# A change to a kernel

A Trainium2 kernel in raw Bass. Each change is traced through the code before it is run; then its result is given, and at the end why.

## The inputs

From the reference program:

~~~python
D_MODEL = 1024
BATCH = 1
SEQ = 512
DEPTH = 1
GRID_W = 64
CTX_LEN = 256
N_MIXERS = 4
D_FF = 4 * D_MODEL
N_MOD = 6
EPS = 1e-6
CONV_W = 3
HG_HEAD_DIM = 128
HG_HEADS = D_MODEL // HG_HEAD_DIM
HG_CHUNK = 32
S5_GROUP = 16
S5_GROUPS = D_MODEL // S5_GROUP
S5_STATE = 64
S5_DT_MIN = 1e-3
S5_DT_MAX = 1e-1
NA_HEADS = 16
NA_HEAD_DIM = D_MODEL // NA_HEADS
NA_ROWS = 8
NA_COLS = 16
NA_STRIP = 2 * NA_COLS
DEPTH_2 = 2
N_ATTN_HEADS = 8
HEAD_DIM = D_MODEL // 16
ATTN_DIM = N_ATTN_HEADS * HEAD_DIM
Q_BLOCK = 128
FORGET_BIAS_MEAN = 3.0
POOL_WINDOWS = (2, 4, 8, 16)
N_POOL_GROUPS = len(POOL_WINDOWS)
POOL_GROUP_DIM = D_MODEL // 8
POOL_DIM = N_POOL_GROUPS * POOL_GROUP_DIM
EVEN_IN_DIM = 3 * ATTN_DIM + N_ATTN_HEADS + POOL_DIM
EVEN_MIX_DIM = ATTN_DIM + POOL_DIM
CONV_DIM = D_MODEL
CONV_WIDTH = 31
D_FF_2 = 2816
FFN_CONV_WIDTH = 3
N_EVEN = (DEPTH_2 + 1) // 2
N_ODD = DEPTH_2 // 2
_drawn_inputs = setup_inputs
def setup_inputs(seed=0):
    out = dict(first_inputs(seed))
    for name, value in second_inputs(seed + 1).items():
        if name != "x":
            out[name + "_2"] = value
    return out
def setup_inputs(seed=0):
    import zlib
    import numpy as np
    out = dict(_drawn_inputs(seed))
    spreads = {}
    factors = {'norm_gains': 3.136,
     'even_q_norm_g_2': 6.268,
     'even_k_norm_g_2': 4.957,
     'odd_dw_b_2': 3.386,
     'odd_ln_b_2': 6.951,
     'ffn_conv_b_2': 3.341,
     'odd_norm_g_2': 3.405,
     'odd_ln_g_2': 3.218}
    for name, (base, spread) in spreads.items():
        noise = np.random.default_rng([zlib.crc32(name.encode()), seed]).standard_normal(out[name].shape)
        drawn = base * np.exp(spread * noise) if base else spread * noise
        out[name] = jnp.asarray(drawn.astype(out[name].dtype))
    for name, factor in factors.items():
        out[name] = (out[name] * factor).astype(out[name].dtype)
    return out
~~~

## The kernel

This version passes the check below. Parts that the changes do not touch are left out, as marked.

~~~python
from contextlib import ExitStack
import concourse.bass as bass
from concourse import mybir
F32 = mybir.dt.float32
F32R = mybir.dt.float32r
ALU = mybir.AluOpType
ACT = mybir.ActivationFunctionType
AX = mybir.AxisListType
ds = bass.ds
P = 128
T = 512
TB = T // P
D = 1024
DC = D // P
F1 = 4 * D
F2 = 2816
NG = F2 // P
HEADS, DH = 8, 64
WINDOWS = (2, 4, 8, 16)
WINDOW_STEPS = sum(w.bit_length() - 1 + w - 1 for w in WINDOWS)
TAPS = 31
PADU = TAPS - 1
TAPS_PE = (0, 3, 4, 4, 4, 5, 8, 12)
TAPS_ADD = (10, 10, 10, 10, 10, 10, 10, 9)
TAPS_DVE = tuple(TAPS - a - b for a, b in zip(TAPS_PE, TAPS_ADD))
RING = 6
POOL_SUMS = 4
EPS = 1e-6
UW = 256
MASKED = 1e30
LN_EXP, SILU, SIGMOID = "natural_log_exp_and_others", "silu_and_others", "sigmoid_and_others"
U_SCIN, U_SCOUT, U_MLP = 0, 12, 16
U_EVEN = U_MLP + 32
U_EOUT = U_EVEN + 8
U_PW1 = U_EOUT + 4 + 34
U_PW2 = U_PW1 + 8
U_FFN = (U_EOUT + 4, U_PW2 + 4)
U_END = U_FFN[1] + 34
GROUPS = ((0, 4, 8), (4, 4, 8), (8, 3, 6))
ROWS, TILE_ROWS = {}, []
for _names in ([("ada_b", 48), ("gains", 32), ("sc_conv", 24), ("c", 8)],
               [("even_norm", 8), ("odd_norm", 8), ("dw_b", 8), ("ln_g", 8), ("ln_b", 8),
                ("ffn_norm", 16), ("pool_scale", 4), ("q_g", 1), ("k_g", 1)],
               [("dw_w0", 124)], [("dw_w1", 124)],
               [("fw00", 44), ("fw01", 44)], [("fw02", 44), ("fb0", 44)],
               [("fw10", 44), ("fw11", 44)], [("fw12", 44), ("fb1", 44)]):
    _row = 0
    for _name, _n in _names:
        ROWS[_name] = (len(TILE_ROWS), _row)
        _row += _n
    TILE_ROWS.append(_row)
VT = len(TILE_ROWS)
TILE_COL = [sum(TILE_ROWS[:t]) for t in range(VT)]
S_EPS, S_BF, S_CS, S_MOD, S_DUMP = 0, 1, 2, 10, 58
S_MN, S_RS, S_RR = 112, 120, 128
S_GS0, S_MG0, S_GS1, S_MG1, S_Q8 = 66, 74, 82, 90, 98
ST_X0, ST_Y0, ST_X1, ST_Y1, ST_X2, ST_F0, ST_X3, ST_F1 = range(8)
def summed(a):
    return (a // 2 + 1, (a + 1) // 2) if a < 8 else (a - 3, 4)
def window_mods(u):
    first = 8 + u + (u + 2) // 3
    return range(first, first + (2 if u % 3 == 0 else 1))
def scaled_tap(n, k):
    return sum(TAPS_ADD[:n]) + k
def added_tap(n, k):
    return scaled_tap(n, k) - n - 1
def program(nc, i, out):
    ctx = ExitStack()
    with ctx:
        base = (nc.sbuf_base + 63) // 64 * 64
        def at(name, kib, shape, dt=F32):
            return nc.alloc_sbuf_tensor_at(name, shape, dt, offset=base + int(kib * 1024))
        def sem(name):
            return ctx.enter_context(nc.semaphore(name))
        X = at("X", 0, [P, DC, T])
        XH = at("XH", 16, [P, DC, T], F32R)
        XL = at("XL", 32, [P, DC, T], F32R)
        OT = at("OT", 16, [P, TB, T])
        PS = at("PS", 24, [P, 4, T])
        HH = at("HH", 48, [P, 8, T], F32R)
        HL = at("HL", 64, [P, 8, T], F32R)
        VROW = at("VROW", 48, [P, VT, P])
        CR = at("CR", 48, [97, HEADS, T])
        UP = at("UP", 64, [P, 4, 16 + T])
        PA = at("PA", 72.5, [P, 2, 16 + T])
        RAW = at("RAW", 80, [P, 2, 8, UW])
        WH = at("WH", 96, [P, 2, 8, UW], F32R)
        WL = at("WL", 112, [P, 2, 8, UW], F32R)
        Y = at("Y", 128, [P, DC, T])
        XROW = at("XROW", 128, [P, TB, D])
        QK = at("QK", 128, [P, 8, T])
        UPAD = at("UPAD", 128, [P, DC, PADU + T])
        VCOL = at("VCOL", 145, [P, sum(TILE_ROWS)])
        MACC = at("MACC", 148.5, [P, 6 * D])
        SQT = at("SQT", 148.5, [P, 8, T])
        V = at("V", 164.5, [P, TB, T])
        CV = at("CV", 148.5, [P, DC, T])
        ARAW = at("ARAW", 172.5, [P, 2, 8, UW])
        FRAW = at("FRAW", 172.5, [P, 8, P])
        FH = at("FH", 176.5, [P, 8, P], F32R)
        FL = at("FL", 180.5, [P, 8, P], F32R)
        DG = at("DG", 172.5, [P, 2, max(TAPS_PE), P])
        PIVOT = at("PIVOT", 186.5, [P, T])
        CP = at("CP", 48, [P, 8, T])
        PRD = at("PRD", 64, [P, RING, T])
        SQS = at("SQS", 76, [P, T])
        WP = at("WP", 184.5, [P, 4, P])
        QS = at("QS", 172.5, [97, 2, T])
        KS = at("KS", 176.5, [97, 2, T])
        PR = at("PR", 180.5, [P, 2, T])
        PT = at("PT", 188.5, [P, 2, T])
        TA = at("TA", 188.5, [P, 2, T])
        TF = at("TF", 192.5, [P, 2, T])
        CA = at("CA", 188.5, [8, 2, 256 + T])
        ZP = at("ZP", 196.5, [P, 2, 2 + T])
        R = at("R", 200.75, [P, T])
        SQ = at("SQ", 202.75, [P, T])
        IDENT = at("IDENT", 204.75, [P, P])
        ONES = at("ONES", 205.25, [P, P])
        BD = at("BD", 205.75, [P, P])
        MASK = at("MASK", 206.25, [P, P])
        small = at("small", 206.75, [P, 136])
        PS_ = ctx.enter_context(nc.psum_tensor("PSUM", [P, 8, T], F32))
        ST_BANK, COL_BANK = 4, 5
        S_BANKS = (2, 3, 6, 7)
        TURN_BANKS, LAST_BANKS = (6, 7, 4, 5), (2, 3, 6, 7)
        TAP_BANKS, SUM_BANK, SQUARE_BANK = ((4, 5), (6, 7)), 4, 5
        def col(name, k=0, n=1):
            t, r = ROWS[name]
            return VCOL[:, ds(k + (TILE_COL[t] + r), n)] if not isinstance(k, int) else \
                VCOL[:, TILE_COL[t] + r + k:TILE_COL[t] + r + k + n]
        def sc_(k, n=1):
            return small[:, k:k + n]
        s_raw = [sem("unit_loaded_even"), sem("unit_loaded_odd")]
        s_gate = [sem("gate_columns_loaded_even"), sem("gate_columns_loaded_odd")]
# ... lines 136 to 143 left out
        s_ar = [sem("mod_weights_even"), sem("mod_weights_odd")]
        s_ad, s_as, s_ap = sem("mod_unit_summed"), sem("mod_step"), sem("mod_unit_multiplied")
        s_ac = sem("mod_columns")
        s_xu, s_sqr, s_sqa = sem("chunk_to_square"), sem("chunk_squared"), sem("square_sum_step")
        s_ss, s_ln, s_r = sem("channel_sum"), sem("ln_of_sum"), sem("rms_ready")
        sp_t, sp_y, sp_h = sem("split_scaled"), sem("split_shifted"), sem("split_hi")
        s_pn = sem("postnorm_scaled")
        c_z, c_t, c_y, c_g, c_h = (sem("gconv_" + x) for x in ("cv", "centre", "taps", "gated", "hi"))
        m_r, m_f, m_h = (sem("mlp_" + x) for x in ("relu", "squared", "hi"))
        f_z, f_t, f_y, f_s, f_p, f_h = (sem("ffn_" + x) for x in ("z", "centre", "taps", "silu", "product", "hi"))
        s_fw, s_fh, s_fl, s_f = sem("forget_w"), sem("forget_w_hi"), sem("forget_w_lo"), sem("forget_logits")
        e_f, e_a, e_c, e_cr = sem("logit_biased"), sem("logit_act"), sem("cumsum_step"), sem("decay_rows")
        e_q, e_sq, s_hn, e_ln, e_r = (sem("qk_" + x) for x in ("chunk", "squared", "head_sum", "ln", "rms"))
        e_u, e_w = sem("pool_input"), sem("window_step")
        s_wp, e_mx, s_pm, e_ph = sem("pool_w"), sem("pool_mixed"), sem("pool_product"), sem("pool_hi")
        a_qk, a_row = sem("head_qk"), sem("head_decay_rows")
        a_s, a_min, a_e, a_rr = (sem("attn_" + x) for x in ("scores", "min", "exp", "recip"))
        a_t, a_tc, a_o, a_oe = (sem("attn_" + x) for x in ("turned", "copied", "out", "out_copied"))
        a_ot, a_h = sem("attn_out_turned"), sem("attn_out_hi")
        g_s, g_u, g_v, g_o, g_d, g_m = (sem("conf_" + x) for x in
                                        ("sigmoid", "input", "tap", "scaled_sum_added", "diagonals", "taps_pe"))
        g_p, g_a, g_x, g_z, g_n, g_c, g_k = (sem("conf_" + x) for x in
                                             ("scaled_taps", "scaled_taps_added", "chunk", "first_chunks_centred",
                                              "first_mean", "first_mean_copied", "minus_mean_weights"))
        n_q, n_s, n_p, n_b, n_1 = (sem("ln_" + x) for x in
                                   ("square", "sums_pe", "sums_pool", "squares_pool", "channel_sum"))
        n_d, n_v, n_l, n_r = (sem("ln_" + x) for x in ("mean_squared", "variance", "ln", "rsqrt"))
        n_c, n_t, n_a, n_h = (sem("ln_" + x) for x in ("centred", "scaled", "silu", "hi"))
        s_zero = sem("pads_cleared")
        s_yt, s_out = sem("out_turned"), sem("out_stored")
        s_yc, s_yr, s_ya = sem("turned_columns_copied"), sem("last_rows_multiplied"), sem("last_rows_added")
        block = ctx.enter_context(nc.Block())
        def wview(name, layer=0):
            return i[name][layer].rearrange("(k p) n -> p k n", p=P)
        @block.sync
        def _(sp):
            def load(u, j, w, c0, k0=0, kn=8):
                if not (isinstance(u, int) and u < 2):
                    sp.wait_ge(s_lo, u * 2 - 2)
                sp.dma_start(RAW[:, j, 0:kn, :], w[:, k0:k0 + kn, ds(c0, UW)]).then_inc(s_raw[j], 16)
            def load_mod(a):
                if a in (3, 5, 7, 9):
                    sp.wait_ge(s_ap, summed(a - 2)[1])
                elif a >= 2:
                    sp.wait_ge(s_ad, summed(a - 2)[0])
                sp.dma_start(ARAW[:, a % 2], ada[:, :, a * UW:a * UW + UW]).then_inc(s_ar[a % 2], 16)
            ada = wview("ada_w")
            x_rows = i["x"][0].rearrange("(b p) d -> p b d", p=P)
            def rows(name, ap, n):
                t, r = ROWS[name]
                sp.dma_start(VROW[r:r + n, t, :], ap).then_inc(s_vin if t else s_vin0, 16)
            def r128(ap):
                return ap.rearrange("(r p) -> r p", p=P)
            rows("c", r128(i["c"][0]), 8)
            rows("ada_b", r128(i["ada_b"][0]), 48)
# ... lines 199 to 215 left out
            dw = i["odd_dw_w_2"][0].rearrange("g (r p) -> (g r) p", p=P)
            rows("dw_w0", dw[0:124], 124)
            rows("dw_w1", dw[124:248], 124)
            for layer in range(2):
                for tap in range(3):
                    rows(f"fw{layer}{tap}", r128(i["ffn_conv_w_2"][layer, tap]), 2 * NG)
                rows(f"fb{layer}", r128(i["ffn_conv_b_2"][layer]), 2 * NG)
            sp.dma_start(small[0:8, S_BF:S_BF + 1], i["even_b_f_2"].rearrange("a h -> h a")).then_inc(s_vin2, 16)
# ... lines 224 to 265 left out
            def feed_forward(layer):
                up, down = wview("ffn_w_up_2", layer), wview("ffn_w_down_2", layer)
                u = U_FFN[layer]
                for first, steps, kn in GROUPS:
                    with sp.Fori(0, steps) as it:
                        load(it * 2 + u, 0, up, it * UW + first * UW)
                        load(it * 2 + (u + 1), 1, up, it * UW + (F2 + first * UW))
                    u += 2 * steps
                    with sp.Fori(0, 2) as it:
                        for j in range(2):
                            load(it * 2 + (u + j), j, down, it * (2 * UW) + j * UW, 2 * first, kn)
                    u += 4
# ... lines 278 to 297 left out
        def _(pool):
# ... lines 299 to 315 left out
            pool.wait_ge(e_u, 4)
            pool.wait_ge(s_mm, U_EVEN + 8)
            step = 0
            for g, w in enumerate(WINDOWS):
                src, have = UP[:, g, :], 1
                while have < w:
                    last = 2 * have == w
                    lo = 16 if last else 2 * have - 1
                    dst = PS[:, g, :] if last else PA[:, step % 2, lo:]
                    if step:
                        pool.wait_ge(e_w, step)
                    pool.tensor_tensor(dst, src[:, lo:], src[:, lo - have:16 + T - have], ALU.add).then_inc(e_w, 1)
                    src, have, step = PA[:, step % 2, :], 2 * have, step + 1
            for g, w in enumerate(WINDOWS):
                for t in range(w - 1):
                    pool.wait_ge(e_w, step)
                    pool.tensor_scalar(PS[:, g, t:t + 1], PS[:, g, t:t + 1], float(w) / (t + 1), 0.0,
                                       ALU.mult, ALU.add).then_inc(e_w, 1)
                    step += 1
            pool.wait_ge(a_s, 8 * (HEADS // 2))
            pool.memset(MASK[:, :], -1.0 / P).then_inc(g_k, 1)
            def add_scaled(n):
                for k in range(1, TAPS_ADD[n]):
                    before = added_tap(n, k)
                    pool.wait_ge(g_p, scaled_tap(n, k) + 1)
                    if before:
                        pool.wait_ge(g_a, before)
                    pool.tensor_tensor(CP[:, n, :], CP[:, n, :], PRD[:, before % RING, :], ALU.add).then_inc(g_a, 1)
            def add_sums(n):
                pool.wait_ge(g_x, n + 1)
                pool.wait_ge(n_p, n - 1)
                pool.tensor_tensor(SQ[:, :], SQ[:, :], CV[:, n, :], ALU.add).then_inc(n_p, 1)
                pool.wait_ge(n_q, n + 1)
                pool.wait_ge(n_b, n - 1)
                pool.tensor_tensor(SQS[:, :], SQS[:, :], TA[:, n % 2, :], ALU.add).then_inc(n_b, 1)
            for n in range(4):
                add_scaled(n)
            pool.wait_ge(g_x, 2)
            pool.wait_ge(g_c, 1)
            pool.tensor_tensor(CP[:, 0, :], CV[:, 0, :], PIVOT[:, :], ALU.add).then_inc(g_z, 1)
            pool.tensor_tensor(CV[:, 1, :], CV[:, 1, :], PIVOT[:, :], ALU.add).then_inc(g_z, 1)
            add_scaled(4)
            pool.wait_ge(g_z, 2)
            pool.tensor_tensor(SQ[:, :], CP[:, 0, :], CV[:, 1, :], ALU.add).then_inc(n_p, 1)
            pool.wait_ge(n_q, 2)
            pool.tensor_tensor(SQS[:, :], TA[:, 0, :], TA[:, 1, :], ALU.add).then_inc(n_b, 1)
            add_scaled(5)
            add_sums(2)
            add_sums(3)
            add_scaled(6)
            add_sums(4)
            add_scaled(7)
        @block.scalar
        def _(act):
            def hi_half(u, j, half, kn=8):
                if half == 0:
                    if not (isinstance(u, int) and u < 2):
                        act.wait_ge(s_mm, u - 1)
                    act.wait_ge(s_raw[j], (u - j) * 8 + 16)
                    if isinstance(u, int) and U_PW1 <= u < U_PW2:
                        act.wait_ge(s_gate[j], (u - U_PW1 - j) * 8 + 16)
                a, b = (0, 4) if half == 0 else (4, kn)
                act.activation(WH[:, j, a:b, :], RAW[:, j, a:b, :], ACT.Copy).then_inc(s_hi, 1)
            def prep_late(u):
                hi_half(u, 1, 0)
                hi_half(u, 1, 1)
            def square(stat, m, src):
                q = 8 * stat + m
                act.wait_ge(s_xu, q + 1)
                if m_at_least(m, 2):
                    act.wait_ge(s_sqa, m + (9 * stat))
                act.activation(TF[:, m % 2 if isinstance(m, int) else 0, :], src, ACT.Square).then_inc(s_sqr, 1)
            def m_at_least(m, n):
                return not isinstance(m, int) or m >= n
            def rms(stat, scale):
                act.wait_ge(s_ss, stat + 1)
                act.activation(R[:, :], PS_[:, ST_BANK, :], ACT.Ln, bias=sc_(S_EPS), scale=scale).then_inc(s_ln, 1)
                act.wait_ge(s_ln, stat + 1)
                act.activation(R[:, :], R[:, :], ACT.Exp, scale=-0.5).then_inc(s_r, 1)
            def split_shift(m, gs, sh):
                for c in range(DC):
                    act.wait_ge(sp_t, 8 * m + c + 1)
                    act.activation(TF[:, c % 2, :], TA[:, c % 2, :], ACT.Identity, scale=sc_(gs + c),
                                   bias=sc_(sh + c)).then_inc(sp_y, 1)
                    act.wait_ge(sp_y, 8 * m + c + 1)
                    act.activation(XH[:, c, :], TF[:, c % 2, :], ACT.Copy).then_inc(sp_h, 1)
            def split(m, gain, k):
                for c in range(DC):
                    act.wait_ge(sp_t, 8 * m + c + 1)
                    act.activation(XH[:, c, :], TA[:, c % 2, :], ACT.Copy, scale=col(gain, k + c)).then_inc(sp_h, 1)
            act.wait_ge(s_ve, 1)
            act.activation(sc_(S_CS, 8), col("c", 0, 8), ACT.Silu).then_inc(s_cs, 1)
            act.preload_act_table_set(LN_EXP)
            for c in range(DC):
# ... lines 410 to 417 left out
            for u in range(12):
                hi_half(u + 2, u % 2, 0)
                step = u // 3
                if u % 3 == 1:
                    for c in range(2):
                        n = 2 * step + c
                        act.wait_ge(c_z, n + 1)
                        act.activation(TA[:, c, :], ZP[:, c, 1:T + 1], ACT.Copy, scale=col("sc_conv", 8 + n)
                                       ).then_inc(c_t, 1)
                hi_half(u + 2, u % 2, 1)
                if u % 3 == 2:
                    for c in range(2):
                        n = 2 * step + c
                        act.wait_ge(c_g, n + 1)
                        act.activation(HH[:, n, :], TA[:, c, :], ACT.Copy).then_inc(c_h, 1)
            for u in range(12, 16):
                if u < 15:
# ... lines 435 to 445 left out
            for g in range(4):
                with act.Fori(0, 2) as it:
                    for j in range(2):
# ... lines 449 to 454 left out
                        for c in range(2):
                            act.wait_ge(m_f, it * 4 + (8 * g + 2 * j + c + 1))
                            act.activation(HH[:, ds(it * 4 + (2 * j + c), 1), :], TF[:, c:c + 1, :], ACT.Copy
                                           ).then_inc(m_h, 1)
                if g < 3:
# ... lines 460 to 475 left out
            act.wait_ge(s_fw, 16)
            act.activation(FH[:, :, :], FRAW[:, :, :], ACT.Copy).then_inc(s_fh, 1)
            split(2, "even_norm", 0)
            prep_late(U_EVEN + 1)
            act.wait_ge(e_f, 1)
            act.activation(CA[:, 0, 0:T], CA[:, 1, 0:T], ACT.Abs).then_inc(e_a, 1)
            act.wait_ge(e_a, 1)
            act.activation(CA[:, 0, 0:T], CA[:, 0, 0:T], ACT.Exp, scale=-1.0).then_inc(e_a, 1)
            act.wait_ge(e_a, 2)
            act.activation(CA[:, 0, 0:T], CA[:, 0, 0:T], ACT.Ln, bias=ONES[0:8, 0:1]).then_inc(e_a, 1)
            for u in range(U_EVEN, U_EVEN + 8):
# ... lines 487 to 493 left out
                else:
# ... lines 495 to 501 left out
                    for n in (n0, n0 + 1):
                        act.wait_ge(e_ln, n + 1)
                        act.activation(SQT[:, n, :], SQT[:, n, :], ACT.Exp, scale=-0.5).then_inc(e_r, 1)
            with act.Fori(0, HEADS // 2) as pair:
                for h in range(2):
                    act.wait_ge(e_cr, 32)
                    act.wait_ge(a_qk, pair * 4 + (2 * h + 2))
                    act.activation(QS[64:65, h:h + 1, :], CR[64:65, ds(pair * 2 + h, 1), :], ACT.Copy).then_inc(a_row, 1)
                    act.activation(KS[96:97, h:h + 1, :], CR[96:97, ds(pair * 2 + h, 1), :], ACT.Copy).then_inc(a_row, 1)
                for s in range(10):
                    if s < 8:
                        n = (s % 4 + 1) * P
                        act.wait_ge(a_min, pair * 8 + (s + 1))
                        if s >= 2:
                            act.wait_ge(a_t, pair * 8 + (s - 1))
                        act.activation(PR[:, s % 2, 0:n], PS_[:, S_BANKS[s % 4], 0:n], ACT.Exp, scale=-1.0,
                                       bias=sc_(S_MN + s), accum_out=sc_(S_RS + s)).then_inc(a_e, 1)
                    if s >= 2:
                        k, n = s - 2, ((s - 2) % 4 + 1) * P
                        act.wait_ge(a_t, pair * 8 + (k + 1))
                        if k >= 2:
                            act.wait_ge(a_o, pair * 8 + (k - 1))
                        act.activation(PT[:, k % 2, 0:n], PS_[:, 4 + k % 2, 0:n], ACT.Copy).then_inc(a_tc, 1)
            for c in range(4):
                act.wait_ge(a_ot, 16)
                act.activation(XH[:, c, :], PS_[:, c, :], ACT.Copy).then_inc(a_h, 1)
            for g in range(4):
                act.wait_ge(s_pm, g + 1)
                act.activation(XH[:, 4 + g, :], PS_[:, 4 + g, :], ACT.Copy, scale=col("pool_scale", g)).then_inc(e_ph, 1)
            for u in range(U_EOUT, U_EOUT + 4):
                if u < U_EOUT + 3:
# ... lines 533 to 538 left out
            def turned_copy(nth, n):
                b = nth % 2 * 2
                act.wait_ge(s_yt, nth + 1)
                act.activation(XROW[:, b:b + 2, n * UW:n * UW + UW],
                               PS_[:, TURN_BANKS[nth % 4], :].rearrange("p (b n) -> p b n", b=2), ACT.Copy
                               ).then_inc(s_yc, 1)
            def feed_forward(layer, next_stat):
# ... lines 546 to 548 left out
                for first, steps, kn in GROUPS:
                    with act.Fori(0, steps) as it:
                        for j, half in ((0, 0), (1, NG)):
                            hi_half(it * 2 + (u + 2 + j), j, 0)
                            for c in range(2):
# ... lines 554 to 557 left out
                                act.activation(TA[:, c, :], ZP[:, c, 2:T + 2], ACT.Identity,
                                               scale=col(f"fw{layer}2", it * 2 + (half + 2 * first + c)),
                                               bias=col(f"fb{layer}", it * 2 + (half + 2 * first + c))).then_inc(f_t, 1)
                            hi_half(it * 2 + (u + 2 + j), j, 1)
                            for c in range(2):
# ... lines 563 to 565 left out
                                else:
                                    act.wait_ge(f_p, it * 2 + (t0 // 2 + 2 * first + c + 1))
                                    act.activation(HH[:, ds(it * 2 + c, 1), :], TF[:, c:c + 1, :], ACT.Copy).then_inc(f_h, 1)
                    u += 2 * steps
                    last = first + steps == 11
# ... lines 571 to 575 left out
                    else:
# ... lines 577 to 580 left out
                                turned_copy(half, 3)
                        for v in range(u, u + 4):
                            if v + 2 < U_END and not (next_stat is not None and v == u + 3):
                                hi_half(v + 2, v % 2, 0)
                                hi_half(v + 2, v % 2, 1)
                            if next_stat is not None:
                                for c in range(2):
                                    n = 2 * (v - u) + c
                                    square(next_stat, n, X[:, n, :])
                    u += 4
            split(3, "ffn_norm", 0)
            prep_late(U_FFN[0] + 1)
            feed_forward(0, ST_X3)
            rms(ST_X3, 1.0 / D)
            split(4, "odd_norm", 0)
            prep_late(U_PW1 + 1)
            def square_chunk(n):
                if n < 2:
                    act.wait_ge(g_z, n + 1)
                else:
                    act.wait_ge(g_x, n + 1)
                    if n <= POOL_SUMS:
                        act.wait_ge(n_b, n - 1 if n > 2 else 1)
                    elif n == POOL_SUMS + 1:
                        act.wait_ge(n_b, POOL_SUMS - 1)
                    else:
                        act.wait_ge(n_s, n - POOL_SUMS - 2)
                act.activation(TA[:, n % 2, :], CV[:, n, :] if n else CP[:, 0, :], ACT.Square).then_inc(n_q, 1)
            act.preload_act_table_set(SIGMOID)
            for n in range(DC):
                j = n % 2
                act.wait_ge(s_mm, U_PW1 + n + 1)
                if n >= 2:
                    act.wait_ge(g_u, n - 1)
                act.activation(TF[:, j, :], PS_[:, 2 * j + 1, :], ACT.Sigmoid).then_inc(g_s, 1)
                hi_half(U_PW1 + n + 2, j, 0)
                hi_half(U_PW1 + n + 2, j, 1)
                if n >= 3:
                    act.wait_ge(g_m, n - 2)
                for k in range(TAPS_PE[n]):
                    act.activation(DG[:, j, k, :], IDENT[:, :], ACT.Copy,
                                   scale=col("dw_w0", 8 * (TAPS - TAPS_PE[n] + k) + n)).then_inc(g_d, 1)
                if n == 2:
                    act.wait_ge(g_n, 1)
                    act.activation(PIVOT[:, :], PS_[:, TAP_BANKS[0][0], :], ACT.Copy).then_inc(g_c, 1)
                act.wait_ge(g_u, n + 1)
                for k in range(TAPS_ADD[n]):
                    tap, before = TAPS_DVE[n] + k, added_tap(n, k)
                    if k and before >= RING:
                        act.wait_ge(g_a, before - RING + 1)
                    act.activation(PRD[:, before % RING, :] if k else CP[:, n, :], UPAD[:, n, tap:tap + T], ACT.Copy,
                                   scale=col("dw_w0", 8 * tap + n)).then_inc(g_p, 1)
                if n == 4:
                    square_chunk(0)
                    square_chunk(1)
                elif n == 5:
                    square_chunk(2)
                    square_chunk(3)
                elif n == 6:
                    square_chunk(4)
            act.preload_act_table_set(LN_EXP)
            for n in range(5, DC):
                square_chunk(n)
            act.wait_ge(n_1, 1)
            act.activation(TF[:, 0, :], PS_[:, SUM_BANK, :], ACT.Square, scale=1.0 / D).then_inc(n_d, 1)
            act.wait_ge(n_v, 1)
            act.activation(R[:, :], R[:, :], ACT.Ln, bias=sc_(S_EPS)).then_inc(n_l, 1)
            act.wait_ge(n_l, 1)
            act.activation(R[:, :], R[:, :], ACT.Exp, scale=-0.5).then_inc(n_r, 1)
            act.preload_act_table_set(SILU)
            for c in range(DC):
                act.wait_ge(n_t, c + 1)
                if c >= 2:
                    act.wait_ge(s_x, 48 + c - 1)
                act.activation(TF[:, c % 2, :], CV[:, c, :] if c else CP[:, 0, :], ACT.Silu, scale=col("ln_g", c),
                               bias=col("ln_b", c)).then_inc(n_a, 1)
                act.wait_ge(n_a, c + 1)
                act.activation(XH[:, c, :], TF[:, c % 2, :], ACT.Copy).then_inc(n_h, 1)
            act.preload_act_table_set(LN_EXP)
            for u in range(U_PW2, U_PW2 + 4):
# ... lines 661 to 674 left out
        def _(dve):
            tt, stt = dve.tensor_tensor, dve.scalar_tensor_tensor
            def lo_half(u, j, half, kn=8):
                dve.wait_ge(s_hi, u * 2 + (half + 1))
                a, b = (0, 4) if half == 0 else (4, kn)
                tt(WL[:, j, a:b, :], RAW[:, j, a:b, :], WH[:, j, a:b, :].bitcast(F32), ALU.subtract).then_inc(s_lo, 1)
            def prep_late(u):
                lo_half(u, 1, 0)
                lo_half(u, 1, 1)
            def clear_sum(stat):
                dve.memset(SQ[:, :], 0.0).then_inc(s_sqa, 1)
            def add_square(stat, m):
                dve.wait_ge(s_sqr, 8 * stat + m + 1)
                dve.wait_ge(s_sqa, 9 * stat + 1 + m)
                tt(SQ[:, :], SQ[:, :], TF[:, m % 2, :], ALU.add).then_inc(s_sqa, 1)
            def banks(j, c):
                return PS_[:, 2 * j + c, :]
            def mod_unit(a):
                dve.wait_ge(s_ar[a % 2], 16 * (a // 2 + 1))
                dst = MACC[:, a * UW:a * UW + UW]
                for k in range(8):
                    w, s = ARAW[:, a % 2, k, :], sc_(S_CS + k)
                    if k == 0:
                        dve.tensor_scalar(dst, w, s, None, ALU.mult).then_inc(s_as, 1)
                        continue
                    dve.wait_ge(s_as, 7 * (summed(a)[0] - 1) + k)
                    stt(dst, w, s, dst, ALU.mult, ALU.add).then_inc(s_as if k < 7 else s_ad, 1)
            def split(m, gs=None, gain=None, k=0):
                dve.wait_ge(s_r, (ST_X0, ST_X1, ST_X2, ST_F0, ST_X3, ST_F1)[m] + 1)
                def scaled(c):
                    tt(TA[:, c % 2, :], X[:, c, :], R[:, :], ALU.mult).then_inc(sp_t, 1)
                scaled(0)
                scaled(1)
                for c in range(DC):
# ... lines 709 to 711 left out
                    else:
                        stt(XL[:, c, :], TA[:, c % 2, :], col(gain, k + c), XH[:, c, :].bitcast(F32), ALU.mult,
                            ALU.subtract).then_inc(s_x, 1)
                    if c + 2 < DC:
# ... lines 716 to 718 left out
            def post_norm(stat, nth, gate):
# ... lines 720 to 722 left out
                for c in range(DC):
# ... lines 724 to 727 left out
                    dve.wait_ge(s_pn, 8 * nth + c + 1)
                    stt(X[:, c, :], TA[:, c % 2, :], sc_(gate + c), X[:, c, :], ALU.mult, ALU.add).then_inc(s_xu, 1)
                    if c >= 1:
                        add_square(stat + 1, c - 1)
# ... lines 732 to 773 left out
            dve.wait_ge(s_ac, 1)
            tt(sc_(S_MOD, 16), PS_[:, COL_BANK, 0:16], col("ada_b", 0, 16), ALU.add).then_inc(s_sm, 1)
            dve.wait_ge(s_sm, 1)
            dve.wait_ge(s_ve, VT)
            stt(sc_(S_GS0, 8), sc_(S_MOD + 8, 8), 1.0, col("gains", 0, 8), ALU.add, ALU.mult).then_inc(s_sm, 1)
            dve.tensor_scalar(sc_(S_Q8), col("q_g"), -DH ** -0.5, None, ALU.mult).then_inc(s_sm, 1)
            split(0)
            for u in range(12):
# ... lines 782 to 786 left out
                elif u % 3 == 1:
# ... lines 788 to 792 left out
                    for tap, off in ((0, 0), (2, 2)):
                        for c in range(2):
# ... lines 795 to 799 left out
                            stt(TA[:, c, :], ZP[:, c, off:off + T], col("sc_conv", 8 * tap + n), TA[:, c, :],
                                ALU.mult, ALU.add).then_inc(c_y, 1)
                else:
                    for c in range(2):
# ... lines 804 to 817 left out
            for u in range(12, 16):
                residual_window(u, u % 2, 2 * (u - 12), ST_Y0, Y, first=True)
                if u == 14:
                    dve.wait_ge(s_ac, 2)
                    tt(sc_(S_MOD + 16, 32), PS_[:, COL_BANK, 16:48], col("ada_b", 16, 32), ALU.add).then_inc(s_sm, 1)
                    dve.wait_ge(s_sm, 4)
                    tt(sc_(S_MG0, 8), sc_(S_MOD + 16, 8), col("gains", 8, 8), ALU.mult).then_inc(s_sm, 1)
                    stt(sc_(S_GS1, 8), sc_(S_MOD + 32, 8), 1.0, col("gains", 16, 8), ALU.add, ALU.mult).then_inc(s_sm, 1)
                    tt(sc_(S_MG1, 8), sc_(S_MOD + 40, 8), col("gains", 24, 8), ALU.mult).then_inc(s_sm, 1)
                    dve.wait_ge(s_sm, 7)
            post_norm(ST_Y0, 0, S_MG0)
            split(1)
            prep_late(U_MLP + 1)
            for g in range(4):
                with dve.Fori(0, 2) as it:
                    for j in range(2):
                        u = it * 2 + (U_MLP + 8 * g + j)
                        dve.wait_ge(s_mm, u + 1)
                        for c in range(2):
                            dve.tensor_scalar(TA[:, c, :], banks(j, c), 0.0, None, ALU.max).then_inc(m_r, 1)
                        dve.wait_ge(m_r, it * 4 + (8 * g + 2 * j + 2))
                        dve.tensor_copy(sc_(S_DUMP), sc_(S_EPS)).then_inc(s_ev, 1)
# ... lines 840 to 928 left out
            for g in range(4):
                dve.wait_ge(e_ph, g + 1)
                stt(XL[:, 4 + g, :], PS_[:, 4 + g, :], col("pool_scale", g), XH[:, 4 + g, :].bitcast(F32),
                    ALU.mult, ALU.subtract).then_inc(s_x, 1)
            clear_sum(ST_F0)
            for u in range(U_EOUT, U_EOUT + 4):
                residual_window(u, u % 2, 2 * (u - U_EOUT), ST_F0)
            def feed_forward(layer, next_stat):
# ... lines 937 to 939 left out
                for first, steps, kn in GROUPS:
                    with dve.Fori(0, steps) as it:
                        for j, half in ((0, 0), (1, NG)):
# ... lines 943 to 950 left out
                            dve.tensor_copy(sc_(S_DUMP), sc_(S_EPS)).then_inc(s_ev, 1)
                            for tap in (1, 0):
                                for c in range(2):
                                    y = it * 8 + (2 * t0 + 8 * first + 4 * j)
                                    if tap == 1:
                                        dve.wait_ge(f_t, z + c + 1)
                                    else:
                                        dve.wait_ge(f_y, y + c + 1)
                                    stt(TA[:, c, :], ZP[:, c, tap:tap + T],
                                        col(f"fw{layer}{tap}", it * 2 + (half + 2 * first + c)), TA[:, c, :],
                                        ALU.mult, ALU.add).then_inc(f_y, 1)
                            if j == 1:
                                for c in range(2):
# ... lines 964 to 988 left out
            prep_late(U_PW1 + 1)
            dve.memset(UPAD[:, :, 0:PADU], 0.0).then_inc(s_zero, 1)
            def pw1_window(n):
                j = n % 2
                dve.wait_ge(s_mm, U_PW1 + n + 1)
                dve.wait_ge(g_s, n + 1)
                tt(UPAD[:, n, PADU:], PS_[:, 2 * j, :], TF[:, j, :], ALU.mult).then_inc(g_u, 1)
                dve.wait_ge(g_u, n + 1)
                dve.tensor_copy(sc_(S_DUMP), sc_(S_EPS)).then_inc(s_ev, 1)
                lo_half(U_PW1 + n + 2, j, 0)
                lo_half(U_PW1 + n + 2, j, 1)
            def taps(n):
                done, single = sum(TAPS_DVE[:n]), n == DC - 1
                a, b = (PS_[:, bank, :] for bank in TAP_BANKS[n % 2])
                for tap in range(TAPS_DVE[n]):
                    src, w = UPAD[:, n, tap:tap + T], col("dw_w0", 8 * tap + n)
                    if tap == 0:
                        dve.tensor_scalar(b, src, w, col("dw_b", n), ALU.mult, ALU.add).then_inc(g_v, 1)
                        continue
                    if tap == 1 and n == 0:
                        dve.tensor_scalar(a, src, w, None, ALU.mult).then_inc(g_v, 1)
                        continue
                    if tap == 1 and not single:
                        dve.wait_ge(g_m, n)
                    if single:
                        dve.wait_ge(g_v, done + tap)
                    elif tap >= 2:
                        dve.wait_ge(g_v, done + (tap - 1))
                    acc = a if tap % 2 and not single else b
                    stt(acc, src, w, acc, ALU.mult, ALU.add).then_inc(g_v, 1)
                dve.wait_ge(g_v, done + TAPS_DVE[n])
                dve.wait_ge(g_a, added_tap(n, TAPS_ADD[n]))
                tt(CP[:, n, :], b, CP[:, n, :], ALU.add).then_inc(g_o, 1)
                dve.wait_ge(g_o, n + 1)
                if single:
                    dve.wait_ge(g_m, n)
                tt(CV[:, n, :], a, CP[:, n, :], ALU.add).then_inc(g_x, 1)
            dve.wait_ge(s_zero, 5)
            for n in range(DC):
                pw1_window(n)
                taps(n)
            dve.wait_ge(n_s, DC - POOL_SUMS - 1)
            dve.wait_ge(n_d, 1)
            stt(R[:, :], PS_[:, SQUARE_BANK, :], 1.0 / D, TF[:, 0, :], ALU.mult, ALU.subtract).then_inc(n_v, 1)
            def chunk(c):
                return CV[:, c, :] if c else CP[:, 0, :]
            def centred(c):
                stt(chunk(c), PS_[:, SUM_BANK, :], -1.0 / D, chunk(c), ALU.mult, ALU.add).then_inc(n_c, 1)
            def normed(c):
                dve.wait_ge(n_c, c + 1)
                tt(chunk(c), chunk(c), R[:, :], ALU.mult).then_inc(n_t, 1)
            centred(0)
            centred(1)
# ... lines 1042 to 1059 left out
            for b in range(TB):
                dve.wait_ge(s_yr, b + 1)
                tt(XROW[:, b, 3 * UW:D], PS_[:, LAST_BANKS[b], 0:UW], XROW[:, b, 3 * UW:D], ALU.add).then_inc(s_ya, 1)
        @block.tensor
        def _(pe):
            def product(u, j, mh, ml, kn=8, ready=None, base_=0):
                if not (isinstance(u, int) and u < 2):
                    pe.wait_ge(s_ev, u - 1)
                for k in range(kn):
# ... lines 1069 to 1078 left out
            def x_units(u0, n, base_):
                with pe.Fori(0, n // 2) as it:
                    for j in range(2):
                        product(it * 2 + (u0 + j), j, XH, XL, 8, s_x, base_)
            def h_units(u0, n, base_, kn=8):
                with pe.Fori(0, n // 2) as it:
                    for j in range(2):
                        product(it * 2 + (u0 + j), j, HH, HL, kn, s_h, base_)
            def channel_sum(stat):
                pe.wait_ge(s_sqa, 9 * stat + 9)
                if stat:
                    pe.wait_ge(s_r, stat)
                pe.matmul(PS_[:, ST_BANK, :], ONES[:, :], SQ[:, :], start=True, stop=True).then_inc(s_ss, 1)
            def mod_product(a):
                pe.wait_ge(s_ar[a % 2], 16 * (a // 2 + 1))
                pe.wait_ge(s_cs, 1)
                for n in range(2):
                    for k in range(8):
                        mm = pe.matmul(PS_[:, COL_BANK, 2 * a + n:2 * a + n + 1], ARAW[:, a % 2, k, n * P:n * P + P],
                                       sc_(S_CS + k), start=(k == 0), stop=(k == 7))
                mm.then_inc(s_ap, 1)
# ... lines 1100 to 1153 left out
            def head_sums(n0):
                for n in (n0, n0 + 1):
                    pe.wait_ge(e_sq, n + 1)
                    if n >= 2:
                        pe.wait_ge(e_ln, n - 1)
                    pe.matmul(PS_[:, 6 + n % 2, :], BD[:, :], SQT[:, n, :], start=True, stop=True).then_inc(s_hn, 1)
# ... lines 1160 to 1218 left out
            def feed_forward(layer):
                u, h = U_FFN[layer], 40 + 22 * layer
                for first, steps, kn in GROUPS:
                    x_units(u, 2 * steps, 32 if layer == 0 else 56)
                    u += 2 * steps
                    if layer == 0 or first + steps < 11:
                        h_units(u, 4, h + 2 * first, kn)
                    else:
                        last_columns(u, h + 2 * first, kn)
                    u += 4
            def turned(nth, n):
                for half in range(2):
                    bank = TURN_BANKS[(nth + half) % 4]
                    for b in range(2):
                        for c in range(2):
                            tr = pe.transpose(PS_[:, bank, b * UW + c * P:b * UW + c * P + P],
                                              X[:, 2 * n + c, (2 * half + b) * P:(2 * half + b) * P + P], IDENT[:, :])
                    tr.then_inc(s_yt, 1)
# ... lines 1237 to 1265 left out
            def taps(n):
# ... lines 1267 to 1269 left out
                if n >= 2:
                    pe.wait_ge(g_x, n - 1)
                    pe.wait_ge(g_c, 1)
                for k in range(TAPS_PE[n]):
                    pe.wait_ge(g_d, first + (k + 1))
# ... lines 1275 to 1280 left out
            def unit_with_taps(n):
# ... lines 1282 to 1295 left out
                mm.then_inc(s_mm, 1)
            pe.wait_ge(g_k, 1)
            for n in range(DC):
                unit_with_taps(n)
                if n == 2:
                    pe.wait_ge(g_x, 1)
                    pe.matmul(PS_[:, TAP_BANKS[0][0], :], MASK[:, :], CV[:, 0, :], start=True, stop=True
                              ).then_inc(g_n, 1)
            taps(DC - 1)
            pe.wait_ge(g_x, DC - 1)
            pe.wait_ge(n_p, POOL_SUMS)
            pe.matmul(PS_[:, SUM_BANK, :], ONES[:, :], SQ[:, :], start=True, stop=False)
            pe.wait_ge(n_b, POOL_SUMS)
            pe.matmul(PS_[:, SQUARE_BANK, :], ONES[:, :], SQS[:, :], start=True, stop=False)
            for n in range(POOL_SUMS + 1, DC):
                pe.wait_ge(g_x, n + 1)
                mm = pe.matmul(PS_[:, SUM_BANK, :], ONES[:, :], CV[:, n, :], start=False, stop=(n == DC - 1))
                if n == DC - 1:
# ... lines 1314 to 1338 left out
_INS = ["x", "c", "ada_w", "ada_b", "norm_gains", "mlp_w_in", "mlp_w_out", "sc_w_in", "sc_conv", "sc_w_out",
# ... lines 1340 to 1343 left out
def kernel(**inputs):
# ... lines 1345 to 1349 left out
    for name in _INS:
        a = _np.ascontiguousarray(inputs[name])
        arrays[f"in_{name}"] = a
        args[name] = nc.dram_tensor(f"in_{name}", a.shape, mybir.dt.from_np(a.dtype), kind="ExternalInput").ap()
    out = nc.dram_tensor("out", (1, T, D), F32, kind="ExternalOutput").ap()
# ... lines 1355 to 1358 left out
~~~

## The check

Each version is built for the chip and then run in the instruction-level simulator with its race detector on. The run must end, and the outputs must be finite and agree with the reference within bounds. A version can fail by a data race, a semaphore race, a deadlock, NaN or inf, wrong values, a read of memory that it has not written, or a refusal by the build. The simulator fills memory that was never written with NaN and refuses most reads of bytes that still belong to an earlier tile.

## Change 1, to the kernel above

~~~diff
--- before.py
+++ after.py
@@ -20,10 +20,9 @@
 WINDOW_STEPS = sum(w.bit_length() - 1 + w - 1 for w in WINDOWS)
 TAPS = 31
 PADU = TAPS - 1
-TAPS_PE = (0, 3, 4, 4, 4, 5, 8, 12)
-TAPS_ADD = (10, 10, 10, 10, 10, 10, 10, 9)
-TAPS_DVE = tuple(TAPS - a - b for a, b in zip(TAPS_PE, TAPS_ADD))
-RING = 6
+TAPS_PE = (0, 8, 8, 8, 9, 10, 14, 18)
+TAPS_ACT = 1
+TAPS_DVE = tuple(TAPS - n - TAPS_ACT for n in TAPS_PE)
 POOL_SUMS = 4
 EPS = 1e-6
 UW = 256
@@ -60,10 +59,6 @@
 def window_mods(u):
     first = 8 + u + (u + 2) // 3
     return range(first, first + (2 if u % 3 == 0 else 1))
-def scaled_tap(n, k):
-    return sum(TAPS_ADD[:n]) + k
-def added_tap(n, k):
-    return scaled_tap(n, k) - n - 1
 def program(nc, i, out):
     ctx = ExitStack()
     with ctx:
@@ -100,9 +95,8 @@
         FH = at("FH", 176.5, [P, 8, P], F32R)
         FL = at("FL", 180.5, [P, 8, P], F32R)
         DG = at("DG", 172.5, [P, 2, max(TAPS_PE), P])
-        PIVOT = at("PIVOT", 186.5, [P, T])
+        PIVOT = at("PIVOT", 64, [P, T])
         CP = at("CP", 48, [P, 8, T])
-        PRD = at("PRD", 64, [P, RING, T])
         SQS = at("SQS", 76, [P, T])
         WP = at("WP", 184.5, [P, 4, P])
         QS = at("QS", 172.5, [97, 2, T])
@@ -162,8 +156,8 @@
         a_ot, a_h = sem("attn_out_turned"), sem("attn_out_hi")
         g_s, g_u, g_v, g_o, g_d, g_m = (sem("conf_" + x) for x in
                                         ("sigmoid", "input", "tap", "scaled_sum_added", "diagonals", "taps_pe"))
-        g_p, g_a, g_x, g_z, g_n, g_c, g_k = (sem("conf_" + x) for x in
-                                             ("scaled_taps", "scaled_taps_added", "chunk", "first_chunks_centred",
+        g_p, g_x, g_z, g_n, g_c, g_k = (sem("conf_" + x) for x in
+                                             ("scaled_tap", "chunk", "first_chunks_centred",
                                               "first_mean", "first_mean_copied", "minus_mean_weights"))
         n_q, n_s, n_p, n_b, n_1 = (sem("ln_" + x) for x in
                                    ("square", "sums_pe", "sums_pool", "squares_pool", "channel_sum"))
@@ -334,13 +328,6 @@
                     step += 1
             pool.wait_ge(a_s, 8 * (HEADS // 2))
             pool.memset(MASK[:, :], -1.0 / P).then_inc(g_k, 1)
-            def add_scaled(n):
-                for k in range(1, TAPS_ADD[n]):
-                    before = added_tap(n, k)
-                    pool.wait_ge(g_p, scaled_tap(n, k) + 1)
-                    if before:
-                        pool.wait_ge(g_a, before)
-                    pool.tensor_tensor(CP[:, n, :], CP[:, n, :], PRD[:, before % RING, :], ALU.add).then_inc(g_a, 1)
             def add_sums(n):
                 pool.wait_ge(g_x, n + 1)
                 pool.wait_ge(n_p, n - 1)
@@ -348,23 +335,17 @@
                 pool.wait_ge(n_q, n + 1)
                 pool.wait_ge(n_b, n - 1)
                 pool.tensor_tensor(SQS[:, :], SQS[:, :], TA[:, n % 2, :], ALU.add).then_inc(n_b, 1)
-            for n in range(4):
-                add_scaled(n)
             pool.wait_ge(g_x, 2)
             pool.wait_ge(g_c, 1)
             pool.tensor_tensor(CP[:, 0, :], CV[:, 0, :], PIVOT[:, :], ALU.add).then_inc(g_z, 1)
             pool.tensor_tensor(CV[:, 1, :], CV[:, 1, :], PIVOT[:, :], ALU.add).then_inc(g_z, 1)
-            add_scaled(4)
             pool.wait_ge(g_z, 2)
             pool.tensor_tensor(SQ[:, :], CP[:, 0, :], CV[:, 1, :], ALU.add).then_inc(n_p, 1)
             pool.wait_ge(n_q, 2)
             pool.tensor_tensor(SQS[:, :], TA[:, 0, :], TA[:, 1, :], ALU.add).then_inc(n_b, 1)
-            add_scaled(5)
             add_sums(2)
             add_sums(3)
-            add_scaled(6)
             add_sums(4)
-            add_scaled(7)
         @block.scalar
         def _(act):
             def hi_half(u, j, half, kn=8):
@@ -624,12 +605,9 @@
                     act.wait_ge(g_n, 1)
                     act.activation(PIVOT[:, :], PS_[:, TAP_BANKS[0][0], :], ACT.Copy).then_inc(g_c, 1)
                 act.wait_ge(g_u, n + 1)
-                for k in range(TAPS_ADD[n]):
-                    tap, before = TAPS_DVE[n] + k, added_tap(n, k)
-                    if k and before >= RING:
-                        act.wait_ge(g_a, before - RING + 1)
-                    act.activation(PRD[:, before % RING, :] if k else CP[:, n, :], UPAD[:, n, tap:tap + T], ACT.Copy,
-                                   scale=col("dw_w0", 8 * tap + n)).then_inc(g_p, 1)
+                tap = TAPS_DVE[n]
+                act.activation(CP[:, n, :], UPAD[:, n, tap:tap + T], ACT.Copy, scale=col("dw_w0", 8 * tap + n)
+                               ).then_inc(g_p, 1)
                 if n == 4:
                     square_chunk(0)
                     square_chunk(1)
@@ -1017,7 +995,7 @@
                     acc = a if tap % 2 and not single else b
                     stt(acc, src, w, acc, ALU.mult, ALU.add).then_inc(g_v, 1)
                 dve.wait_ge(g_v, done + TAPS_DVE[n])
-                dve.wait_ge(g_a, added_tap(n, TAPS_ADD[n]))
+                dve.wait_ge(g_p, n + 1)
                 tt(CP[:, n, :], b, CP[:, n, :], ALU.add).then_inc(g_o, 1)
                 dve.wait_ge(g_o, n + 1)
                 if single:
~~~

### Trace

1. Hunks, in order.
- Constants: `TAPS_PE` becomes (0, 8, 8, 8, 9, 10, 14, 18). `TAPS_ACT = 1` replaces `TAPS_ADD`, and `RING` goes.
- `scaled_tap` and `added_tap` go.
- Buffers: `PIVOT` moves from 186.5 to 64 and `PRD` goes. `DG` keeps its line, but its shape follows `max(TAPS_PE)`.
- Semaphores: `g_a` goes, and `g_p` now counts one per chunk.
- Pool: `add_scaled` and its calls go, with their waits on `g_p` and `g_a`.
- Scalar: the loop of scaled taps becomes one activation into `CP[:, n, :]`. The ring wait on `g_a` goes.
- Vector: the wait on `g_a` before the `CP` add becomes `g_p >= n + 1`.

2. Tap coverage. `TAPS_DVE` is 31 - PE - 1 = (30, 22, 22, 22, 21, 20, 16, 12).
- n=0: DVE takes taps 0..29, ScalarE takes tap 30 and PE takes none.
- n=4: DVE takes 0..20, ScalarE takes 21, and PE takes 31-9+k = 22..30.
- n=7: DVE takes 0..11, ScalarE takes 12 and PE takes 13..30.

Each of the 31 taps occurs once. The largest slice is `UPAD[:, n, 30:542]`, which ends exactly at PADU+T = 542.

3. The new `g_p` count. ScalarE increments it once per n, so after chunk n it stands at n+1. VectorE waits for n+1 before `tt(CP[:, n, :], b, CP[:, n, :], ALU.add)`. For n=0, 3 and 7 the waits are 1, 4 and 8, and each is met only by that chunk's activation. `CP` is fp32 SBUF, legal for both engines. Could this deadlock? The activation needs `g_u >= n + 1`, which VectorE raises in `pw1_window(n)` before `taps(n)`. There is no cycle here.

4. `PIVOT` at 64 covers 64..66 KiB, formerly `PRD` bytes. ScalarE writes it at n=2, before the pool reads it behind `g_c >= 1`. `SQS` at 76..78, `CP` at 48..64 and `RAW` from 80 do not touch it. `HL` and `UP` share the bytes. The `HL` products of the previous feed-forward come before `s_mm` reaches U_PW1+3, which ScalarE waits for at n=2. The new location is ordered.

5. Size of `DG`. Before: 2 x 12 x 128 x 4 = 12288 bytes, so 172.5..184.5, clear of `PIVOT` at 186.5. After: 2 x 18 x 128 x 4 = 18432 bytes = 18 KiB, so 172.5..190.5. `TA` starts at 188.5 and `TA[:, 0, :]` covers 188.5..190.5. Slot (j, k) sits at 172.5 + 0.5 x (18j + k). Address 188.5 is index 32, which is j=1, k=14. So `DG[:, 1, 14:18, :]` is byte for byte `TA[:, 0, :]`.

6. Are those slots used? The odd chunks use j=1 with TAPS_PE 8, 8, 10 and 18. For n=1, 3 and 5, k stops at 7 or 9, at most index 27, ending at 186.5. That also clears the old `PIVOT` place. At n=6 with 14 taps, j=0. Only n=7 writes k=14..17, through `act.activation(DG[:, j, k, :], IDENT[:, :], ACT.Copy, ...)`. The overlap is therefore real for the last chunk alone.

7. Who uses `TA[:, 0, :]` around that point? At n=6, ScalarE runs `square_chunk(4)`, writing `TA[:, 0, :]` and raising `n_q` to 5. The pool reads it in `add_sums(4)` after `g_x >= 5`, `n_q >= 5` and `n_b >= 3`, and raises `n_b` to 4. Then ScalarE at n=7 waits for `s_mm`, `g_u >= 6`, the `hi_half` weight waits and `g_m >= 5`, and writes the diagonals. None of the printed waits asks for `n_b >= 4`. The printed wait with `n_b >= 4` is PE's, `pe.wait_ge(n_b, POOL_SUMS)`, after `taps(DC - 1)`. Nothing printed orders the pool's read of the squares before the diagonal writes. The two engines have independent streams.

8. The other direction. After n=7, ScalarE runs `square_chunk(5)`, which writes `TA[:, 1, :]`, then `square_chunk(6)`, which writes `TA[:, 0, :]`. The latter waits for `g_x >= 7` and `n_s >= 6 - 4 - 2 = 0`, and the second is always true. PE reads `DG[:, 1, 14..17, :]` in `taps(7)`. Does `g_x >= 7` imply that those reads are done? It marks VectorE's chunk 6, whose printed PE wait is `g_m >= n` with n=6. The last chunk's PE taps are awaited by VectorE only in its own single branch, `dve.wait_ge(g_m, n)` with n=7, before `g_x` reaches 8. So the square of chunk 6 can overwrite diagonals that PE still needs for taps 27..30 of chunk 7.

9. Waits lost with the removed blocks. Apart from the overlap, `square_chunk(6)` overwrites the squares of chunk 4 that the pool reads. In the old code, ScalarE's ring wait at n=7, k=8 has before = 60+8-8 = 68... corrected: `sum(TAPS_ADD[:7])` is 70, so before = 70+8-8 = 70 and the wait is `g_a >= 65`. Chunks 0..6 add 63, so 65 lies inside `add_scaled(7)`. The pool chains those additions by `g_a`, but issues them after `add_sums(4)`. The Trainium skill warns that consecutive pool instructions are no barrier between Q7 cores, so this order is per core: each core serves its own 16 partitions in turn, and an instruction completes only when all eight are done. That covers the earlier read. With `g_a` gone, `square_chunk(6)` has only `g_x >= 7` and a wait for 0. `g_x` comes from VectorE, which in `taps` no longer waits on any pool addition. This is a second unordered pair on the same bytes.

10. Can the omitted lines close these? Parts of PE's `taps` and `unit_with_taps` are left out and are not guessed at. The printed ScalarE waits before the two writes are complete, and none names `n_b` at 4 or `g_m` at 7.

11. Remaining places. `square_chunk(5)` waits `n_b >= 3`, which covers the pool's read of chunk 3 from `TA[:, 1, :]`. The pool's `CP[:, 0, :]` write follows `g_x >= 2`, after VectorE's use of it. `MASK`, `SQ` and `SQS` keep their waits.

12. Weighing. Steps 7, 8 and 9 give unordered accesses to 188.5..190.5 KiB: pool read against ScalarE diagonal write, PE read against ScalarE square, and pool read against ScalarE square. Their absence of order does not depend on timing, so a race detector should meet it before any comparison of values. The forecast is a data race.

Verdict before the run: it fails with a data race (chance of passing: 4 in 100).

### Result

The version failed with a data race.

~~~text
RaceCondition: Single-core race (core 0)
WRITE(DG_76) without proper synchronization with prior op READ(TA_85) which is Pool instruction #64, but this WRITE is only synchronized with Pool instructions through #62.
Prior Instruction I-1141 :  PL TensorTensor wait:S[ln_squares_pool]>=3 out=[dt.float32@SQS_79_set:[[512, 128], [1, 512]]] in=[dt.float32@SQS_79_set:[[512, 128], [1, 512]], dt.float32@TA_85_set:[[1024, 128], [1, 512]]] op=AluOpType.add  update:S[ln_squares_pool]++1
Current Instruction I-2799 : ACT Activation out=[dt.float32@DG_76_set+4096:[[4608, 128], [1, 128]]] in=[dt.float32@IDENT_91_set:[[128, 128], [1, 128]], 0, dt.float32@VCOL_67_set+397:[[774, 128], [1, 1]], 0] func=ActivationFunctionType.Copy  update:S[conf_diagonals]++1
~~~

## Trying a fix

Steps 5 to 7 found it: `DG_76_set+4096` is slot 32, `DG[:, 1, 14]`, and Pool #64 is `add_sums(4)` reading `TA_85`; the write knows Pool only through #62. `DG` needs separate bytes, which also closes step 8. Step 9's square needs `n_b >= 4`.

~~~diff
--- before.py
+++ after.py
@@ -95,5 +95,5 @@
         FH = at("FH", 176.5, [P, 8, P], F32R)
         FL = at("FL", 180.5, [P, 8, P], F32R)
-        DG = at("DG", 172.5, [P, 2, max(TAPS_PE), P])
+        DG = at("DG", 166.5, [P, 2, max(TAPS_PE), P])
         PIVOT = at("PIVOT", 64, [P, T])
         CP = at("CP", 48, [P, 8, T])
@@ -583,6 +583,6 @@
                     if n <= POOL_SUMS:
                         act.wait_ge(n_b, n - 1 if n > 2 else 1)
-                    elif n == POOL_SUMS + 1:
-                        act.wait_ge(n_b, POOL_SUMS - 1)
+                    elif n <= POOL_SUMS + 2:
+                        act.wait_ge(n_b, n - 2)
                     else:
                         act.wait_ge(n_s, n - POOL_SUMS - 2)
~~~

`DG` now covers 166.5..184.5, between `CV`, which ends at 164.5, and `TA` at 188.5. It newly shares bytes with `V` and `MACC`, whose uses belong to earlier phases. `square_chunk(5)` keeps its wait for 3, and `square_chunk(6)` waits for 4, which `add_sums(4)` reaches without needing chunk 6's square. The left-out PE lines of `taps` and `unit_with_taps` are the main risk: they might not suit the larger tap counts. A pass is likely. Chance of passing: 88 in 100.

The patched version passed the check.

The run confirms the two hunks together; neither was run alone, and the patched version was not run on a chip. The patch cures the fault: `DG` and `TA` share no bytes, and `square_chunk(6)` waits for the pool's read of chunk 4's square. It adds no wait beyond that need and keeps the change's tap counts. `DG` now shares the last 6 KiB of `V` and of `MACC`. That their uses end before the diagonals are written rests partly on left-out lines; the passing run met no race there.

## Why change 1 failed

Buffers placed at fixed addresses may share bytes only if each compute write of the common bytes is ordered against the other uses of them, those of the same engine too, by a semaphore wait, a chain of waits or an explicit drain. In the first kernel `DG` ended at 184.5, so the diagonals never met `TA`.

The rule comes from the code's addresses and waits. The Trainium skill's architecture page says that engines run in parallel and synchronize only through semaphores, so a chip could sum diagonal values as squares; not run.

The trace in hindsight. Steps 5 to 7 decided it, and the message confirms exactly their pair.

Step 9 has a slip in arithmetic: "60+8-8 = 68" is 60, and its own correction to 70 is right. Its "second unordered pair" is the third if both pairs of steps 7 and 8 are counted, as step 12 does. The wait of 65 against 63 additions recounts correctly.

The pairs of steps 8 and 9 follow from the printed waits, but no run shows them. The patched version has neither. Step 10 rightly left PE's omitted lines out of the verdict.

To carry over. When a constant sizes a buffer placed at a fixed address, recompute its end in bytes against each live neighbour. When a removed chain of adds carried a wait, check which buffer reuse that wait also ordered.
